# A change to a kernel

A Trainium2 kernel in raw Bass. Each change is traced through the code before it is run; then its result is given, and at the end why.

## The inputs

From the reference program:

~~~python
D_MODEL = 1024
BATCH = 1
SEQ = 256
DEPTH = 2
N_EVEN = (DEPTH + 1) // 2
N_ODD = DEPTH // 2
MLA_HEADS = 8
MLA_Q_RANK = 384
MLA_KV_RANK = 256
MLA_NOPE = 64
MLA_ROPE = 32
MLA_V = 64
MLA_QK = MLA_NOPE + MLA_ROPE
Q_BLOCK = 128
RET_HEADS = 8
RET_DK = 64
RET_DV = 64
RET_CHUNK = 128
RET_DECAY_BASE = 5.0
GLA_HEADS = 4
GLA_DK = 128
GLA_DV = 256
GLA_GATE_RANK = 16
GLA_TAU = 16.0
GLA_CHUNK = 64
D_FF = 2816
CONV_W = 3
ROPE_THETA = 10000.0
EPS = 1e-6
EVEN_SPLIT = (MLA_Q_RANK, MLA_KV_RANK, MLA_ROPE,
              RET_HEADS * RET_DK, RET_HEADS * RET_DK, RET_HEADS * RET_DV, RET_HEADS * RET_DV)
EVEN_IN = MLA_Q_RANK + MLA_KV_RANK + MLA_ROPE + 2 * RET_HEADS * RET_DK + 2 * RET_HEADS * RET_DV
EVEN_OUT = MLA_HEADS * MLA_V + RET_HEADS * RET_DV
ODD_SPLIT = (GLA_HEADS * GLA_DK, GLA_HEADS * GLA_DK, GLA_HEADS * GLA_DV, GLA_HEADS * GLA_DV,
             GLA_GATE_RANK, GLA_GATE_RANK)
ODD_OUT = GLA_HEADS * GLA_DV
GRID_W = 64
CTX_LEN = 256
ATT_HEADS = 8
def setup_inputs(seed=0):
    out = dict(first_inputs(seed))
    for name, value in second_inputs(seed + 1).items():
        if name != "x":
            out[name + "_2"] = value
    return out
def setup_inputs(seed=0):
    import zlib
    import numpy as np
    out = dict(_drawn_inputs(seed))
    spreads = {}
    factors = {'mla_q_norm': 8.0,
     'mla_kv_norm': 8.0,
     'mla_q_head_norm': 8.0,
     'mla_k_head_norm': 8.0,
     'ret_out_norm': 4.107,
     'gla_b_gate_fwd': 3.365,
     'gla_b_gate_bwd': 3.527,
     'gla_out_norm': 3.943,
     'ffn_conv_b': 3.226,
     'norm1_g_2': 7.67,
     'norm2_g_2': 5.42,
     'conv_b_2': 64.0,
     'attn_sink_2': 8.0,
     'g_att_2': 8.0,
     'g_ml_2': 8.0,
     'b_router_2': 6.631,
     'final_g_2': 7.998}
    for name, (base, spread) in spreads.items():
        noise = np.random.default_rng([zlib.crc32(name.encode()), seed]).standard_normal(out[name].shape)
        drawn = base * np.exp(spread * noise) if base else spread * noise
        out[name] = jnp.asarray(drawn.astype(out[name].dtype))
    for name, factor in factors.items():
        out[name] = (out[name] * factor).astype(out[name].dtype)
    return out
~~~

## The kernel

This version passes the check below. Parts that the changes do not touch are left out, as marked.

~~~python
from collections import namedtuple
from contextlib import ExitStack
import numpy as np
import concourse.bass as bass
from concourse import mybir
from concourse.alu_op_type import AluOpType as ALU
ACT = mybir.ActivationFunctionType
AX = mybir.AxisListType
F32 = mybir.dt.float32
I32 = mybir.dt.int32
F32R = mybir.dt.float32r
P = 128
T = 256
TT = T // P
D = 1024
KD = D // P
F = 2816
KF = F // P
EPS = 1e-6
HUGE = 1e30
MH, MQK, MNOPE, MROPE, MV = 8, 96, 64, 32, 64
CQ, CKV = 384, 256
EVEN = dict(cq=0, ckv=384, kr=640, rq=672, rk=1184, rv=1696, rg=2208, end=2720)
ODD = dict(q=0, k=512, v=1024, r=2048, gf=3072, gb=3088, end=3104)
RH, RD = 8, 64
GH, GK, GV, GC, GR, TAU = 4, 128, 256, 64, 16, 16.0
AH, AG, AD = 8, 2, 64
LH, LK, LV = 4, 64, 128
CAP = 15.0
NE = 8
IN2 = dict(q=0, k=512, v=640, conv=768, mv=1280, o=1792, g=2304)
SLOTS = 6
HIS = 3
SLOT = 2048
CPE = KF + KF // 2
# ... lines 36 to 57 left out
Piece = namedtuple("Piece", "name at row0 row1 col0 col1")
NP = KF // 2
NM = 256
def size_of(piece):
    parts = piece if isinstance(piece, list) else [piece]
    return sum((p.row1 - p.row0) * (p.col1 - p.col0) for p in parts) // P
def laid_out(weights, piece):
    parts = piece if isinstance(piece, list) else [piece]
    tiles = [weights[p.name][p.at][p.row0:p.row1, p.col0:p.col1].reshape(-1, P, p.col1 - p.col0) for p in parts]
# ... lines 67 to 122 left out
        self.engine, self.sig, self.order, self.steps, self.told = engine, sig, sig(name), 0, {}
# ... lines 124 to 127 left out
    def tell(self, ins, name):
        ins.then_inc(self.sig(name), 1)
        self.told[name] = self.told.get(name, 0) + 1
        self.engine.wait_ge(self.sig(name), self.told[name])
    def wait(self, name, n):
        self.engine.wait_ge(self.sig(name), n)
def build(nc, A, out):
    ctx = ExitStack()
    with ctx:
# ... lines 137 to 139 left out
        def sig(name):
            if name not in sems:
                sems[name] = ctx.enter_context(nc.semaphore(name))
            return sems[name]
# ... lines 144 to 146 left out
        ring, ring_lo = sb_twice("ring", [P, SLOTS, SLOT])
        ring_hi = sb("ring_hi", [P, HIS, SLOT], F32R)
        res = sb("res", [P, 2, KD, T])
        h, h_lo = sb_twice("h", [P, 2, KD, T])
# ... lines 151 to 160 left out
        ps = ctx.enter_context(nc.psum_tensor("ps", [P, 8, 512], F32))
        def keep(name, n):
            return cst[:, CST[name]:CST[name] + n]
        def col(name, i):
            return cols[:, COLS[name] + i:COLS[name] + i + 1]
# ... lines 166 to 176 left out
        pe_ = area(areaA, 0, TT, EVEN["end"])
        qh = area(areaA, 5440, TT, MH, MQK)
        kv = area(areaA, 6976, TT, MH, 128)
# ... lines 180 to 195 left out
        po = area(areaA, 0, TT, ODD["end"])
# ... lines 197 to 223 left out
        h_hi = area(extra, 0, 2, KD, T)
# ... lines 225 to 237 left out
        sel8, before, slots, slot = (moe_const[:, a:b] for a, b in ((0, NE * P), (NE * P, NE * P + P),
                                                                    (NE * P + P, NE * P + 2 * P),
                                                                    (NE * P + 2 * P, NE * P + 2 * P + 2)))
# ... lines 241 to 254 left out
        chunks = []
        slot_loads = [0] * SLOTS
# ... lines 257 to 262 stand in the diff
            return [(sq, x, d) for sq in range(2 - l) for x in range(LH) for d in range(2)]
        Att = namedtuple("Att", "tag items keys nbuf scale dk")
# ... lines 265 to 274 left out
        def _(pe):
# ... lines 276 to 288 left out
            def chunk(src, n, pattern, **dims):
                i = len(chunks)
                assert n == size_of(src)
                view = ring[:, i % SLOTS, 0:n].rearrange(pattern, **dims)
                slot_loads[i % SLOTS] += 16
                chunks.append([src, ring[:, i % SLOTS, 0:n], None, slot_loads[i % SLOTS]])
# ... lines 295 to 308 stand in the diff
                chunks[-1][2] = (chunk_used, used[0])
# ... lines 310 to 313 left out
            def mm(o, l, r, start=True, stop=True):
                return pe.matmul(o, l, r, start=start, stop=stop, skip_group_check=True)
            def mm3(o, left, right, start, stop):
                mm(o, left(0), right(0), start, False)
                mm(o, left(0), right(1), False, False)
                return mm(o, left(1), right(0), False, stop)
            def sum_squares(tag, halves):
# ... lines 321 to 324 left out
                for k in range(KD):
                    m = mm(ps[:, u.bank, 0:n * T], ones, h[:, 0:n, k, :] if n > 1 else h[:, 0, k, :],
# ... lines 327 to 359 stand in the diff
                for t in tiles:
                    pe.wait_ge(sig("mix_ready"), MIXED[tag] + t + 1)
                    for g in range(2):
                        u = take(tag, "mixT", t, g)
                        for j in range(4):
                            f = 4 * g + j
# ... lines 366 to 372 stand in the diff
                    if halves == 1:
# ... lines 374 to 379 stand in the diff
                        release_with(u)
                    else:
# ... lines 382 to 387 stand in the diff
                        release_with(u)
                us = {}
# ... lines 390 to 474 left out
                filled[0] += n
# ... lines 476 to 483 stand in the diff
                for g, (a, n) in enumerate(((0, 3), (3, 2))):
# ... lines 485 to 552 left out
            transpose_mix("even", mix0, range(TT))
            out_project("even_out", ("w_out_even", 0), 1, 2 * (MIXED["even"] + TT))
# ... lines 555 to 569 stand in the diff
# ... lines 570 to 649 left out
# ... lines 650 to 681 stand in the diff
# ... lines 682 to 687 left out
                for t in both:
                    if t < 2 or l == 0:
                        u = take("aqT", l, t)
                        for j in range(4):
                            src = ro[:, t, j * P:(j + 1) * P] if t < 2 else p2[:, t, j * P:(j + 1) * P]
# ... lines 693 to 727 left out
                pe.wait_ge(sig("proj_act"), PROJ[f"mv{l}"])
                pe.wait_ge(sig("proj_dve"), PROJ[f"mv{l}"])
# ... lines 730 to 747 left out
                for n, (sq, x, d) in enumerate(steps):
# ... lines 749 to 752 left out
                    for t in range(TT):
                        tiles = [i for i, s in enumerate(STILES[sq])
# ... lines 755 to 760 left out
                tiles = both if l == 0 else xs
# ... lines 762 to 770 stand in the diff
# ... lines 771 to 901 left out
        def _(sp):
# ... lines 903 to 907 left out
            for n, (src, view, _, _) in enumerate(chunks):
                if n >= SLOTS:
                    sp.wait_ge(*chunks[n - SLOTS][2])
                end = at + P * size_of(src)
                sp.dma_start(view, A["stream"][at:end].rearrange("(p n) -> p n", p=P)).then_inc(slot_full[n % SLOTS], 16)
                at = end
            def load_expert(pair, n):
                e, c = divmod(n, CPE)
                slot = moe["plan"][n][0]
                sp.dma_start(ring[:, slot, :], A["experts"][pair * 2 + e, c, :, :]).then_inc(slot_full[slot], 16)
            for n in range(SLOTS):
                sp.wait_ge(*chunks[moe["chunk"] + n - SLOTS][2])
# ... lines 920 to 922 left out
            with sp.Fori(0, last) as i:
                for n in range(SLOTS, 2 * CPE + SLOTS):
                    sem, value, per = moe["plan"][n - SLOTS][2]
# ... lines 926 to 928 left out
            for n in range(SLOTS, 2 * CPE):
                sem, value, per = moe["plan"][n - SLOTS][2]
                sp.wait_ge(sem, last * per + value)
# ... lines 932 to 934 left out
# ... lines 935 to 940 stand in the diff
# ... lines 941 to 944 left out
            def split_hidden(n, src, hi, lo):
                pool.wait_ge(sig("ffn_val"), n + 1)
# ... lines 947 to 960 stand in the diff
            pool.dma_start(res[:, 1, :, :], A["ctxT"]).then_inc(sig("ctx_loaded"), 16)
# ... lines 962 to 967 stand in the diff
                for n, (sq, x, d) in enumerate(lsteps(l)):
                    pool.wait_ge(sig("lweights"), 16 * l + n + 1)
                    ns = len(STILES[sq])
# ... lines 971 to 977 stand in the diff
# ... lines 978 to 982 left out
            with pool.Fori(0, n_passes * (NE // 2)) as i:
                for e in range(2):
                    for j in range(NP):
                        n = e * NP + j
                        hi, lo = (v[:, 2 * j:2 * j + 2, :].rearrange("p a b -> p (a b)") for v in hid)
# ... lines 988 to 991 left out
                        pool.tensor_tensor(lo, mturn[:, n % 2, :], hi.bitcast(F32),
                                           ALU.subtract).then_inc(sig("moe_hidden"), 1)
# ... lines 994 to 996 left out
        def look(engine, *key):
            u = uses[key]
            engine.wait_ge(bank_full[u.bank], u.nth + 1)
            return u
        def free(lane, ins, u, name=None):
            ins.then_inc(bank_free[u.bank], 1)
# ... lines 1003 to 1011 stand in the diff
                        ins = copy(dst(t, a - c0, b - c0), ps[:, u.bank, 0:b - a])
                        free(lane, ins, u)
            lane.engine.sem_inc(sig(name), 1)
# ... lines 1015 to 1028 left out
        def _(act):
            L = Lane(act, sig, "act_step")
            def copy(dst, src):
                return act.activation(dst, src, ACT.Copy)
            def rstd(dst, src, n):
                L.step(act.activation(dst, src, ACT.Ln, bias=eps, scale=1.0 / n))
            def norm(tag, n, before):
                act.wait_ge(*before)
                L.tell(act.activation(h[:, 0:n, :, :], res[:, 0:n, :, :], ACT.Square), "squares_ready")
                u = look(act, "norm", tag)
                free(L, act.activation(temp[:, 0:n * T], ps[:, u.bank, 0:n * T], ACT.Ln, bias=eps, scale=1.0 / D), u)
                L.tell(act.activation(temp[:, 0:n * T], temp[:, 0:n * T], ACT.Exp, scale=-0.5), "rstd_ready")
# ... lines 1041 to 1056 left out
            def weights_hi(j):
                n = splits[j]
# ... lines 1059 to 1070 stand in the diff
                u = look(act, "modT", i)
# ... lines 1072 to 1086 left out
            L.wait("angle_ready", 1)
# ... lines 1088 to 1095 stand in the diff
                    L.step(act.activation(spare[:, 0:n], pe_[:, t, a:a + n], ACT.Square,
# ... lines 1097 to 1135 left out
                L.tell(act.activation(decay[:, x % 2, :, :], decay[:, x % 2, :, :], ACT.Exp), "ret_d")
# ... lines 1137 to 1160 stand in the diff
                    u = look(act, "gla_T", t, g)
# ... lines 1162 to 1190 left out
            L.wait("gla_sumsq", 1)
# ... lines 1192 to 1213 stand in the diff
                                           bias=cols[0:4, COLS["b_gates"] + 4 * l + g:COLS["b_gates"] + 4 * l + g + 1],
                                           scale=1.0 / CAP), u)
# ... lines 1216 to 1220 left out
                L.wait("proj_dve", PROJ[f"o{l}"])
# ... lines 1222 to 1245 left out
                L.wait("merge_sumsq", l + 1)
# ... lines 1247 to 1261 stand in the diff
                        if m >= 2:
# ... lines 1263 to 1271 left out
            def gathered(dst, half):
                act.activation(xexp[0][:, dst, 4 * half:4 * half + 4, :].rearrange("p k t -> p (k t)"), ps[:, 2, :],
                               ACT.Copy).then_inc(sig("xexp_hi"), 1)
            def turned(i, n):
                act.wait_ge(sig("moe_turn"), i * (2 * NP) + (n + 1))
                act.wait_ge(sig("moe_hidden"), i * (2 * NP) + (n + 1))
                act.activation(mturn[:, n % 2, :], ps[:, 3, 0:NM], ACT.Copy).then_inc(sig("moe_turned"), 1)
            def expert_hi(i, n):
                s, loaded, _ = moe["plan"][n]
                act.wait_ge(slot_full[s], i * moe["per_slot"][s] + loaded)
                sem, value, per = moe["plan"][n - HIS][2]
                act.wait_ge(sem, i * per + (value if n >= HIS else value - per))
                copy(ring_hi[:, (moe["split"] + n) % HIS, :], ring[:, s, :]).then_inc(sig("weights_hi"), 1)
# ... lines 1285 to 1290 left out
            for half in range(2):
                act.wait_ge(sig("gather_full"), half + 1)
# ... lines 1293 to 1318 left out
        def _(dve):
            L = Lane(dve, sig, "dve_step")
            S, TTN, TS, STT = L.step, dve.tensor_tensor, dve.tensor_scalar, dve.scalar_tensor_tensor
            def copy(dst, src):
                return dve.tensor_copy(dst, src)
# ... lines 1324 to 1326 left out
            def norm(n, gain, shift=None, name="h_ready", split=False):
                norms[0] += 1
                L.wait("rstd_ready", norms[0])
                for i in range(n * KD):
                    hf, k = divmod(i, KD)
                    if shift:
                        if k % 4 == 0:
                            S(TTN(h[:, hf, k:k + 4, :], res[:, hf, k:k + 4, :],
                                  bc(temp[:, hf * T:(hf + 1) * T], 1, [P, 4, T]), ALU.mult))
                        ins = TS(h[:, hf, k, :], h[:, hf, k, :], gain(hf, k), shift(hf, k), ALU.mult, ALU.add)
                    else:
                        ins = STT(out=h[:, hf, k, :], in0=res[:, hf, k, :], scalar=gain(hf, k),
                                  in1=temp[:, hf * T:(hf + 1) * T], op0=ALU.mult, op1=ALU.mult)
                    if split:
                        L.tell(ins, "h_raw")
                    else:
# ... lines 1343 to 1352 stand in the diff
                S(TTN(y1, x1, c, ALU.mult))
# ... lines 1354 to 1399 left out
            def mixT(tag, tiles, gain):
                for t in tiles:
                    for g in range(2):
# ... lines 1403 to 1410 stand in the diff
                                free(L, ins, u, "mixT_ready")
# ... lines 1412 to 1435 left out
            c1 = 6.28125
# ... lines 1437 to 1444 left out
            L.tell(TS(ang, ang, 3.141592, -3.141592, ALU.min, ALU.max), "angle_ready")
# ... lines 1446 to 1453 stand in the diff
                    v = pe_[:, t, a:a + n]
# ... lines 1455 to 1459 left out
            for t in range(TT):
                for g, (a, n) in enumerate(((0, 3), (3, 2))):
                    u = look(dve, "mla_cT", t, g)
                    for j in range(n):
                        gain = col("q_norm", j) if g == 0 else col("kv_norm", j)
# ... lines 1465 to 1530 left out
            for t in range(TT):
                v = mix0[:, t, 512:1024]
# ... lines 1533 to 1549 stand in the diff
# ... lines 1550 to 1554 left out
                for m in range(KF):
# ... lines 1556 to 1560 left out
                    L.tell(STT(out=y[:, 0:T - 1], in0=x[:, 1:T], scalar=w[2], in1=y[:, 0:T - 1],
# ... lines 1562 to 1580 stand in the diff
# ... lines 1581 to 1588 left out
            for i in range(4):
                L.wait("gla_kd", i + 1)
                L.wait("proj_act", PROJ["odd_in"])
# ... lines 1592 to 1632 left out
            for t in range(TT):
                v = po[:, t, 0:1024]
# ... lines 1635 to 1640 stand in the diff
# ... lines 1641 to 1644 left out
            for l in range(2):
                for j, name in ((1, "norm1"), (4, "norm2")):
                    g = cols[:, COLS[name] + 8 * l:COLS[name] + 8 * l + 8]
                    m = mods[:, l, 8 * j:8 * j + 8, :]
                    S(STT(out=m, in0=m, scalar=1.0, in1=bc(g, 2, [P, 8, 2]), op0=ALU.add, op1=ALU.mult))
# ... lines 1650 to 1661 stand in the diff
                    w = [col("conv_w2", 20 * l + 4 * i + c) for i in range(5)]
# ... lines 1663 to 1665 left out
                    for i, o in ((0, -2), (1, -1), (3, 1), (4, 2)):
# ... lines 1667 to 1669 left out
                        if i < 4:
# ... lines 1671 to 1678 stand in the diff
                look(dve, "gates", l, 3)
# ... lines 1680 to 1791 left out
                for t in tiles:
# ... lines 1793 to 1795 left out
# ... lines 1796 to 1804 stand in the diff
                        ins = STT(out=v, in0=ps[:, u.bank, hf * T:(hf + 1) * T], scalar=gated(l, 2, hf, m), in1=v,
# ... lines 1806 to 1808 left out
                        else:
# ... lines 1810 to 1829 stand in the diff
# ... lines 1830 to 1958 left out
    I = {k: _np.asarray(v) for k, v in inputs.items()}
# ... lines 1960 to 1992 left out
~~~

## The check

Each version is built for the chip and then run in the instruction-level simulator with its race detector on. The run must end, and the outputs must be finite and agree with the reference within bounds. A version can fail by a data race, a semaphore race, a deadlock, NaN or inf, wrong values, a read of memory that it has not written, or a refusal by the build. The simulator fills memory that was never written with NaN and refuses most reads of bytes that still belong to an earlier tile.

## Change 1, to the kernel above

~~~diff
--- before.py
+++ after.py
@@ -257,6 +257,7 @@
         splits = []
         used = [0]
         moe, ffn2_down = {}, []
+        first_split = {}
         block = ctx.enter_context(nc.Block())
         STILES = {0: [2, 3, 0, 1], 1: [2, 3]}
         def lsteps(l):
@@ -295,14 +296,13 @@
                 pe.wait_ge(slot_full[i % SLOTS], slot_loads[i % SLOTS])
                 return view
             def split_chunk(src, pattern, **dims):
-                i = len(chunks)
-                assert SLOT == size_of(src)
+                i, n = len(chunks), size_of(src)
                 slot_loads[i % SLOTS] += 16
-                chunks.append([src, ring[:, i % SLOTS, :], None, slot_loads[i % SLOTS]])
+                chunks.append([src, ring[:, i % SLOTS, 0:n], None, slot_loads[i % SLOTS]])
                 splits.append(i)
                 pe.wait_ge(sig("weights_lo"), len(splits))
-                return (ring_hi[:, (len(splits) - 1) % HIS, :].rearrange(pattern, **dims),
-                        ring_lo[:, i % SLOTS, :].rearrange(pattern, **dims))
+                return (ring_hi[:, (len(splits) - 1) % HIS, 0:n].rearrange(pattern, **dims),
+                        ring_lo[:, i % SLOTS, 0:n].rearrange(pattern, **dims))
             def release(ins):
                 ins.then_inc(chunk_used, 1)
                 used[0] += 1
@@ -327,33 +327,45 @@
                            k == 0, k == KD - 1)
                 full(m, u)
             norm_count = [0]
-            def project(tag, w, c0, c1, tiles):
+            hs = (h_hi, h_lo)
+            h_tiles = [0, 0]
+            def h_split(n):
+                h_tiles[:] = [h_tiles[1], h_tiles[1] + n * KD]
+            def wait_h(hf, k):
+                pe.wait_ge(sig("h_lo"), h_tiles[0] + hf * KD + k + 1)
+            def project(tag, w, c0, c1, tiles, first=False):
                 for j, a in enumerate(range(c0, c1, 512)):
                     b = min(a + 512, c1)
                     us = []
                     for half in range(2):
-                        v = chunk(Piece(*w, half * 512, (half + 1) * 512, a, b), 4 * (b - a), "p (k c) -> p k c", k=4)
+                        v = split_chunk(Piece(*w, half * 512, (half + 1) * 512, a, b), "p (k c) -> p k c", k=4)
                         for x, t in enumerate(tiles):
                             if half == 0:
                                 us.append(take(tag, j, t))
                             for k in range(4):
                                 kk = 4 * half + k
-                                m = mm(ps[:, us[x].bank, 0:b - a], h[:, t // 2, kk, (t % 2) * P:(t % 2) * P + P],
-                                       v[:, k, :], kk == 0, kk == KD - 1)
+                                if first and j == 0:
+                                    wait_h(t // 2, kk)
+                                m = mm3(ps[:, us[x].bank, 0:b - a],
+                                        lambda s: hs[s][:, t // 2, kk, (t % 2) * P:(t % 2) * P + P],
+                                        lambda s: v[s][:, k, :], kk == 0, kk == KD - 1)
                             if half == 1:
                                 full(m, us[x])
                         if half == 0:
                             release(m)
                     release_with(us[-1])
             def out_project(tag, w, halves, n):
-                pe.wait_ge(sig("mixT_ready"), n)
+                first_split[tag] = len(splits)
                 for c in range(4):
-                    v = chunk(Piece(*w, 0, D, c * 256, (c + 1) * 256), SLOT, "p (k c) -> p k c", k=8)
+                    v = split_chunk(Piece(*w, 0, D, c * 256, (c + 1) * 256), "p (k c) -> p k c", k=8)
                     for m2 in range(2):
                         u = take(tag, 2 * c + m2)
                         for k in range(KD):
-                            m = mm(ps[:, u.bank, 0:halves * T], v[:, k, m2 * P:(m2 + 1) * P],
-                                   h[:, 0:2, k, :] if halves > 1 else h[:, 0, k, :], k == 0, k == KD - 1)
+                            if c == 0 and m2 == 0 and k in (0, 4):
+                                pe.wait_ge(sig("mixT_ready"), n - (k == 0))
+                            m = mm3(ps[:, u.bank, 0:halves * T], lambda s: v[s][:, k, m2 * P:(m2 + 1) * P],
+                                    lambda s: hs[s][:, 0:2, k, :] if halves > 1 else hs[s][:, 0, k, :],
+                                    k == 0, k == KD - 1)
                         full(m, u)
                     release_with(u)
             def transpose_mix(tag, src, tiles):
@@ -366,7 +378,8 @@
                             m = pe.transpose(ps[:, u.bank, j * P:(j + 1) * P], src[:, t, f * P:(f + 1) * P], ident)
                         full(m, u)
             def ffn(tag, wa, wb, wd, halves, first_bank):
-                hs = (h_hi, h_lo)
+                first_split[tag] = len(splits)
+                h_split(halves)
                 for m0 in range(KF):
                     src = [Piece(*w, 0, D, c0 + m0 * P, c0 + (m0 + 1) * P) for w, c0 in (wa, wb)]
                     v = split_chunk(src, "p (k a c) -> p k a c", k=8, a=2)
@@ -374,6 +387,8 @@
                         u = take(tag, "up", m0, bank=m0 % 4)
                         for a in range(2):
                             for k in range(KD):
+                                if m0 == 0 and a == 0:
+                                    wait_h(0, k)
                                 m = mm3(ps[:, u.bank, a * T:(a + 1) * T], lambda s: v[s][:, k, a, :],
                                         lambda s: hs[s][:, 0, k, :], k == 0, k == KD - 1)
                         full(m, u)
@@ -382,6 +397,8 @@
                         for a in range(2):
                             u = take(tag, "up", m0, a, bank=2 * (m0 % 2) + a)
                             for k in range(KD):
+                                if m0 == 0 and a == 0:
+                                    wait_h(1, k)
                                 m = mm3(ps[:, u.bank, :], lambda s: v[s][:, k, a, :], lambda s: hs[s][:, 0:2, k, :],
                                         k == 0, k == KD - 1)
                             full(m, u)
@@ -476,8 +493,9 @@
             pe.wait_ge(sig("cond_ready"), 1)
             fill(FILL["start"])
             sum_squares("even", [0])
-            pe.wait_ge(sig("h_ready"), 1)
-            project("even_in", ("w_in_even", 0), 0, EVEN["end"], range(TT))
+            first_split["even_in"] = len(splits)
+            h_split(1)
+            project("even_in", ("w_in_even", 0), 0, EVEN["end"], range(TT), True)
             fill(FILL["latents"])
             for t in range(TT):
                 pe.wait_ge(sig("mla_c"), t + 1)
@@ -555,15 +573,14 @@
             def first_ffn(l):
                 fill(FILL[f"ffn{l}"])
                 sum_squares(f"ffn{l}", [0])
-                pe.wait_ge(sig("h_ready"), 2 + 2 * l)
-                pe.wait_ge(sig("h_lo"), KD * (l + 1))
                 up = ("ffn_w_up", l)
                 ffn(f"ffn{l}", (up, 0), (up, F), ("ffn_w_down", l), 1, 4)
             first_ffn(0)
             fill(FILL["odd"])
             sum_squares("odd", [0])
-            pe.wait_ge(sig("h_ready"), 3)
-            project("odd_in", ("w_in_odd", 0), 0, ODD["end"], range(TT))
+            first_split["odd_in"] = len(splits)
+            h_split(1)
+            project("odd_in", ("w_in_odd", 0), 0, ODD["end"], range(TT), True)
             pe.wait_ge(sig("proj_act"), PROJ["odd_in"])
             pe.wait_ge(sig("proj_dve"), PROJ["odd_in"])
             for t in range(TT):
@@ -650,32 +667,34 @@
             turn[1] = 8
             for l in range(2):
                 sum_squares(f"n1_{l}", [0, 1])
-                pe.wait_ge(sig("h_ready"), 5 + 2 * l)
                 w = ("w_in_2", l)
                 xs, both = range(TT), range(4)
-                project(f"q{l}", w, 0, 512, both if l == 0 else xs)
-                project(f"kv{l}", w, 512, 768, both)
+                first_split[f"in{l}"] = len(splits)
+                h_split(2)
+                project(f"q{l}", w, 0, 512, both if l == 0 else xs, True)
+                project(f"kv{l}", w, 512, 768, both, l == 1)
                 for c in range(2):
-                    v = chunk(Piece(*w, 0, D, 768 + c * 256, 768 + (c + 1) * 256), SLOT, "p (k c) -> p k c", k=8)
+                    v = split_chunk(Piece(*w, 0, D, 768 + c * 256, 768 + (c + 1) * 256), "p (k c) -> p k c", k=8)
                     for m2 in range(2):
                         u = take("conv", l, 2 * c + m2)
                         for k in range(KD):
                             if l == 0 or c == 1:
-                                m = mm(ps[:, u.bank, :], v[:, k, m2 * P:(m2 + 1) * P], h[:, :, k, :],
-                                       k == 0, k == KD - 1)
+                                m = mm3(ps[:, u.bank, :], lambda s: v[s][:, k, m2 * P:(m2 + 1) * P],
+                                        lambda s: hs[s][:, :, k, :], k == 0, k == KD - 1)
                             else:
-                                m = mm(ps[:, u.bank, 0:T], v[:, k, m2 * P:(m2 + 1) * P], h[:, 0, k, :],
-                                       k == 0, k == KD - 1)
+                                m = mm3(ps[:, u.bank, 0:T], lambda s: v[s][:, k, m2 * P:(m2 + 1) * P],
+                                        lambda s: hs[s][:, 0, k, :], k == 0, k == KD - 1)
                         full(m, u)
                     release_with(u)
                 project(f"mv{l}", w, 1280, 1792, both)
                 project(f"o{l}", w, 1792, 2304, both if l == 0 else xs)
-                v = chunk(Piece(*w, 0, D, 2304, 2320), 128, "p (k c) -> p k c", k=8)
+                v = split_chunk(Piece(*w, 0, D, 2304, 2320), "p (k c) -> p k c", k=8)
                 u = take("gT", l)
                 for t in both:
                     for k in range(KD):
-                        m = mm(ps[:, u.bank, 16 * t:16 * t + 16], h[:, t // 2, k, (t % 2) * P:(t % 2) * P + P],
-                               v[:, k, :], k == 0, k == KD - 1)
+                        m = mm3(ps[:, u.bank, 16 * t:16 * t + 16],
+                                lambda s: hs[s][:, t // 2, k, (t % 2) * P:(t % 2) * P + P],
+                                lambda s: v[s][:, k, :], k == 0, k == KD - 1)
                 full(m, u)
                 release_with(u)
                 pe.wait_ge(sig("gT"), l + 1)
@@ -762,9 +781,9 @@
                 transpose_mix(f"mix{l}", mix2, tiles)
                 out_project(f"out{l}", ("w_out_2", l), 2 if l == 0 else 1, 2 * (MIXED[f"mix{l}"] + len(tiles)))
                 sum_squares(f"n2_{l}", [0, 1] if l == 0 else [0])
-                pe.wait_ge(sig("h_ready"), 6 + 2 * l)
-                if l == 0:
-                    pe.wait_ge(sig("h_lo"), 4 * KD)
+                if l == 1:
+                    pe.wait_ge(sig("h_ready"), 8)
+                else:
                     ffn("ffn2", (("ffn_w1_2", 0), 0), (("ffn_w3_2", 0), 0), ("ffn_w2_2", 0), 2, 4)
             us = []
             for t in range(TT):
@@ -935,6 +954,15 @@
         def _(pool):
             C = A["consts"]
             pool.dma_start(posi, A["pos"]).then_inc(sig("pos_loaded"), 16)
+            rested = [0]
+            def h_rest(n):
+                for i in range(n * KD):
+                    hf, k = divmod(i, KD)
+                    pool.wait_ge(sig("h_hi"), rested[0] + i + 1)
+                    pool.tensor_tensor(h_lo[:, hf, k, :], h[:, hf, k, :], h_hi[:, hf, k, :].bitcast(F32),
+                                       ALU.subtract).then_inc(sig("h_lo"), 1)
+                rested[0] += n * KD
+            h_rest(1)
             pool.wait_ge(sig("mla_qT"), 4)
             pool.dma_start(areaA[:, 5440:6464], C[:, CST["relp"]:CST["relp"] + 1024]).then_inc(sig("rel_loaded"), 16)
             pool.wait_ge(sig("residual"), 1)
@@ -947,14 +975,10 @@
                 pool.tensor_tensor(hi, src, ones[:, 0:1].broadcast_to([P, hi.shape[-1]]), ALU.mult).then_inc(sig("hidden_hi"), 1)
                 pool.wait_ge(sig("hidden_hi"), n + 1)
                 pool.tensor_tensor(lo, src, hi.bitcast(F32), ALU.subtract).then_inc(sig("hidden_ready"), 1)
-            def h_rest(n, first):
-                for i in range(n * KD):
-                    hf, k = divmod(i, KD)
-                    pool.wait_ge(sig("h_hi"), first + i + 1)
-                    pool.tensor_tensor(h_lo[:, hf, k, :], h[:, hf, k, :], h_hi[:, hf, k, :].bitcast(F32),
-                                       ALU.subtract).then_inc(sig("h_lo"), 1)
             for l in range(2):
-                h_rest(1, KD * l)
+                if l:
+                    h_rest(1)
+                h_rest(1)
                 for m in range(KF):
                     split_hidden(KF * l + m, fval[:, m % 2, :], g1[0][:, m, :], g1[1][:, m, :])
             pool.wait_ge(sig("mod_done"), 1)
@@ -962,6 +986,7 @@
             pool.wait_ge(sig("residual"), 4)
             pool.dma_start(areaB[:, 5120:5632], C[:, CST["wmask"]:CST["wmask"] + 512]).then_inc(sig("wmask"), 16)
             for l in range(2):
+                h_rest(2)
                 pool.wait_ge(sig("att_done"), l + 1)
                 pool.dma_start(areaB[:, 2048:3072], C[:, CST["lmask"]:CST["lmask"] + 1024]).then_inc(sig("lmask"), 16)
                 pool.wait_ge(sig("lmask"), 16 * (l + 1))
@@ -971,7 +996,7 @@
                     own = lp[n % 2][:, ns - 2:ns, :]
                     pool.tensor_tensor(own, own, lmask[:, d, :, :], ALU.mult).then_inc(sig("lp"), 1)
                 if l == 0:
-                    h_rest(2, 2 * KD)
+                    h_rest(2)
                     for m in range(KF):
                         if m >= 4:
                             pool.wait_ge(*chunks[ffn2_down[0] + (m - 4) // 2][2])
@@ -1003,9 +1028,10 @@
             lane.engine.wait_ge(bank_free[u.bank], u.nth + 1)
             if name:
                 lane.engine.sem_inc(sig(name), 1)
-        def evacuate(lane, copy, tag, c0, c1, tiles, mine, dst, name):
+        def evacuate(lane, copy, ahead, first, last, tag, c0, c1, tiles, mine, dst, name):
             for j, a in enumerate(range(c0, c1, 512)):
                 b = min(a + 512, c1)
+                ahead(min(first + 2 * j + 4, last))
                 for t in tiles:
                     if t % 2 == mine:
                         u = look(lane.engine, tag, j, t)
@@ -1059,12 +1085,28 @@
                 act.wait_ge(slot_full[n % SLOTS], chunks[n][3])
                 if j >= HIS:
                     act.wait_ge(*chunks[splits[j - HIS]][2])
-                L.tell(copy(ring_hi[:, j % HIS, :], ring[:, n % SLOTS, :]), "weights_hi")
-            def h_rounded(n, first):
+                size = size_of(chunks[n][0])
+                L.tell(copy(ring_hi[:, j % HIS, 0:size], ring[:, n % SLOTS, 0:size]), "weights_hi")
+            his, rounded = [0], [0]
+            def hi_upto(n):
+                while his[0] < n:
+                    weights_hi(his[0])
+                    his[0] += 1
+            def h_rounded(n):
                 for i in range(n * KD):
                     hf, k = divmod(i, KD)
-                    L.wait("h_raw", first + i + 1)
+                    L.wait("h_raw", rounded[0] + i + 1)
                     L.tell(copy(h_hi[:, hf, k, :], h[:, hf, k, :]), "h_hi")
+                rounded[0] += n * KD
+            def mixT_hi(tag, tiles, gain):
+                for t in tiles:
+                    for g in range(2):
+                        u = look(act, tag, "mixT", t, g)
+                        for j in range(4):
+                            f = 4 * g + j
+                            dst, src = h_hi[:, t // 2, f, (t % 2) * P:(t % 2 + 1) * P], ps[:, u.bank, j * P:(j + 1) * P]
+                            scale = 1.0 if gain(f) is None else gain(f)
+                            L.tell(act.activation(dst, src, ACT.Copy, scale=scale), "mixT_hi")
             filled = [0]
             def turned_mod(i):
                 l, c = divmod(i, MOD_PIECES // 2)
@@ -1088,8 +1130,11 @@
             L.step(act.activation(sin, ang, ACT.Sin))
             L.tell(act.activation(cos, ang, ACT.Sin, scale=0.5), "sin_ready")
             fill(FILL["start"])
+            j = first_split["even_in"]
+            hi_upto(j + 2)
             norm("even", 1, (sig("x_loaded"), 16))
-            evacuate(L, copy, "even_in", 0, EVEN["end"], range(TT), 0, lambda t, a, b: pe_[:, t, a:b], "proj_act")
+            h_rounded(1)
+            evacuate(L, copy, hi_upto, j, j + 12, "even_in", 0, EVEN["end"], range(TT), 0, lambda t, a, b: pe_[:, t, a:b], "proj_act")
             L.wait("proj_dve", PROJ["even_in"])
             for t in range(TT):
                 for i, (a, n) in enumerate(((0, CQ), (CQ, CKV))):
@@ -1137,24 +1182,31 @@
             L.wait("ret_sumsq", 1)
             rstd(stat[:, 0:16], stat[:, 0:16], RD)
             L.tell(act.activation(stat[:, 0:16], stat[:, 0:16], ACT.Exp, scale=-0.5), "ret_rstd")
+            def project_out(tag, mix, tiles, gain):
+                j = first_split[tag]
+                hi_upto(j + 2)
+                mixT_hi(mix, tiles, gain)
+                hi_upto(j + 4)
             fill(FILL["even_mix"])
+            project_out("even_out", "even", range(TT), lambda f: col("ret_g", f - 4) if f >= 4 else None)
             def ffn1(l):
                 fill(FILL[f"ffn{l}"])
-                j = l * CPE
-                weights_hi(j)
-                weights_hi(j + 1)
+                j = first_split[f"ffn{l}"]
+                hi_upto(j + 2)
                 norm(f"ffn{l}", 1, (sig("residual"), 1 + 2 * l))
-                h_rounded(1, KD * l)
+                h_rounded(1)
                 for m in range(CPE):
-                    if m + 2 < CPE:
-                        weights_hi(j + m + 2)
+                    hi_upto(j + min(m + 3, CPE))
                     if m < KF:
                         L.wait("conv1", KF * l + m + 1)
                         L.tell(act.activation(fsil[:, m % 2, 0:T], fconv[:, m % 2, 0:T], ACT.Silu), "silu1")
             ffn1(0)
             fill(FILL["odd"])
+            j = first_split["odd_in"]
+            hi_upto(j + 2)
             norm("odd", 1, (sig("residual"), 2))
-            evacuate(L, copy, "odd_in", 0, ODD["end"], range(TT), 0, lambda t, a, b: po[:, t, a:b], "proj_act")
+            h_rounded(1)
+            evacuate(L, copy, hi_upto, j, j + 14, "odd_in", 0, ODD["end"], range(TT), 0, lambda t, a, b: po[:, t, a:b], "proj_act")
             L.wait("proj_dve", PROJ["odd_in"])
             for t in range(TT):
                 for g in range(2):
@@ -1192,22 +1244,27 @@
             rstd(stat[:, 0:8], stat[:, 0:8], GV)
             L.tell(act.activation(stat[:, 0:8], stat[:, 0:8], ACT.Exp, scale=-0.5), "gla_rstd")
             fill(FILL["odd_mix"])
+            project_out("odd_out", "odd", range(TT), lambda f: col("gla_g", f))
             ffn1(1)
             turned_mod(MOD_PIECES - 1)
             act.sem_inc(sig("mod_done"), 1)
             for l in range(2):
                 if l == 0:
                     L.wait("ctx_loaded", 16)
+                j = first_split[f"in{l}"]
+                hi_upto(j + 2)
                 norm(f"n1_{l}", 2, (sig("residual"), 4 + 2 * l))
+                h_rounded(2)
                 before, after = in_stages(l)
-                for tag, a, b, tiles, dst in before:
-                    evacuate(L, copy, tag, a, b, tiles, 0, dst, "proj_act")
+                for i, (tag, a, b, tiles, dst) in enumerate(before):
+                    evacuate(L, copy, hi_upto, j + 2 * i, j + 11, tag, a, b, tiles, 0, dst, "proj_act")
                 for c in range(4):
+                    hi_upto(j + 7 + c // 2)
                     L.wait("conv2", 4 * l + c + 1)
                     v = conv[:, c, :] if l == 0 or c >= 2 else conv[:, c, 0:T]
                     L.tell(act.activation(v, v, ACT.Silu), "conv_done")
-                for tag, a, b, tiles, dst in after:
-                    evacuate(L, copy, tag, a, b, tiles, 0, dst, "proj_act")
+                for i, (tag, a, b, tiles, dst) in enumerate(after):
+                    evacuate(L, copy, hi_upto, j + 6 + 2 * i, j + 11, tag, a, b, tiles, 0, dst, "proj_act")
                 for g in range(4):
                     u = look(act, "gates", l, g)
                     free(L, act.activation(gates[0:4, g, :], ps[0:4, u.bank, :], ACT.Tanh,
@@ -1247,15 +1304,15 @@
                 rstd(stat[:, 0:16], stat[:, 0:16], LV)
                 rstd(stat[:, 16:20], stat[:, 16:20], 512)
                 L.tell(act.activation(stat[:, 0:20], stat[:, 0:20], ACT.Exp, scale=-0.5), "merge_rstd")
+                project_out(f"out{l}", f"mix{l}", range(4) if l == 0 else range(TT),
+                            lambda f: col("g_att", 4 * l + f) if f < 4 else col("g_ml", 4 * l + f - 4))
                 if l == 0:
-                    weights_hi(2 * CPE)
-                    weights_hi(2 * CPE + 1)
+                    hi_upto(first_split["ffn2"] + 2)
                 norm(f"n2_{l}", 2 - l, (sig("residual"), 5 + 2 * l))
                 if l == 0:
-                    h_rounded(2, 2 * KD)
+                    h_rounded(2)
                     for m in range(CPE):
-                        if m + 2 < CPE:
-                            weights_hi(2 * CPE + m + 2)
+                        hi_upto(first_split["ffn2"] + min(m + 3, CPE))
                         if m >= KF:
                             continue
                         u = look(act, "ffn2", "up", m, 0)
@@ -1343,10 +1400,15 @@
                         S(ins)
                 dve.sem_inc(sig(name), 1)
             def weights_lo(j):
-                s = splits[j] % SLOTS
+                s, n = splits[j] % SLOTS, size_of(chunks[splits[j]][0])
                 L.wait("weights_hi", j + 1)
-                L.tell(TTN(ring_lo[:, s, :], ring[:, s, :], ring_hi[:, j % HIS, :].bitcast(F32), ALU.subtract),
+                L.tell(TTN(ring_lo[:, s, 0:n], ring[:, s, 0:n], ring_hi[:, j % HIS, 0:n].bitcast(F32), ALU.subtract),
                        "weights_lo")
+            los, turned = [0], [0]
+            def lo_upto(n):
+                while los[0] < n:
+                    weights_lo(los[0])
+                    los[0] += 1
             def rope(x1, x2, y1, y2, c, s, t1, t2):
                 S(TTN(t1, x1, s, ALU.mult))
                 S(TTN(t2, x2, s, ALU.mult))
@@ -1403,8 +1465,15 @@
                         u = look(dve, tag, "mixT", t, g)
                         for j in range(4):
                             f = 4 * g + j
-                            dst, src = h[:, t // 2, f, (t % 2) * P:(t % 2 + 1) * P], ps[:, u.bank, j * P:(j + 1) * P]
-                            ins = copy(dst, src) if gain(f) is None else TS(dst, src, gain(f), None, ALU.mult)
+                            at = (slice(None), t // 2, f, slice((t % 2) * P, (t % 2 + 1) * P))
+                            src, hi = ps[:, u.bank, j * P:(j + 1) * P], h_hi[at].bitcast(F32)
+                            turned[0] += 1
+                            L.wait("mixT_hi", turned[0])
+                            if gain(f) is None:
+                                ins = TTN(h_lo[at], src, hi, ALU.subtract)
+                            else:
+                                ins = STT(out=h_lo[at], in0=src, scalar=gain(f), in1=hi, op0=ALU.mult,
+                                          op1=ALU.subtract)
                             if j < 3:
                                 S(ins)
                             else:
@@ -1446,8 +1515,10 @@
             L.wait("sin_ready", 1)
             S(TTN(cos, cos, cos, ALU.mult))
             S(TS(cos, cos, -2.0, 1.0, ALU.mult, ALU.add))
-            norm(1, lambda hf, k: col("mix_even", k))
-            evacuate(L, copy, "even_in", 0, EVEN["end"], range(TT), 1, lambda t, a, b: pe_[:, t, a:b], "proj_dve")
+            j = first_split["even_in"]
+            lo_upto(j + 2)
+            norm(1, lambda hf, k: col("mix_even", k), split=True)
+            evacuate(L, copy, lo_upto, j, j + 12, "even_in", 0, EVEN["end"], range(TT), 1, lambda t, a, b: pe_[:, t, a:b], "proj_dve")
             L.wait("mla_c_rstd", 1)
             for t in range(TT):
                 for i, (a, n) in enumerate(((0, CQ), (CQ, CKV))):
@@ -1533,17 +1604,18 @@
                 v3 = v.rearrange("p (a b) -> p a b", a=8)
                 S(TTN(v3, v3, bc(stat[:, 8 * t:8 * t + 8], 2, [P, 8, 64]), ALU.mult))
                 L.tell(TTN(v, v, pe_[:, t, EVEN["rg"]:EVEN["end"]], ALU.mult), "mix_ready")
+            lo_upto(first_split["even_out"] + 2)
             mixT("even", range(TT), lambda f: col("ret_g", f - 4) if f >= 4 else None)
             def add_out(tag):
                 for m in range(KD):
+                    lo_upto(first_split[tag] + min(m // 2 + 3, 4))
                     u = look(dve, tag, m)
                     free(L, TTN(res[:, 0, m, :], ps[:, u.bank, 0:T], res[:, 0, m, :], ALU.add), u)
                 dve.sem_inc(sig("residual"), 1)
             add_out("even_out")
             def ffn1(l):
-                j = l * CPE
-                weights_lo(j)
-                weights_lo(j + 1)
+                j = first_split[f"ffn{l}"]
+                lo_upto(j + 2)
                 norm(1, lambda hf, k: col("ffn", 8 * l + k), split=True)
                 def product(m):
                     u = uses[f"ffn{l}", "up", m]
@@ -1562,19 +1634,20 @@
                                op0=ALU.mult, op1=ALU.add), "conv1")
                     if m:
                         product(m - 1)
-                    weights_lo(j + m + 2)
+                    lo_upto(j + m + 3)
                 product(KF - 1)
-                for m in range(KF + 2, CPE):
-                    weights_lo(j + m)
+                lo_upto(j + CPE)
                 for q in range(4):
                     u = look(dve, f"ffn{l}", "down", 0, q)
                     v = res[:, 0, 2 * q:2 * q + 2, :].rearrange("p a b -> p (a b)")
                     free(L, TTN(v, ps[:, u.bank, :], v, ALU.add), u)
                 dve.sem_inc(sig("residual"), 1)
             ffn1(0)
-            norm(1, lambda hf, k: col("mix_odd", k))
+            j = first_split["odd_in"]
+            lo_upto(j + 2)
+            norm(1, lambda hf, k: col("mix_odd", k), split=True)
             S(dve.memset(gA, 0.0))
-            evacuate(L, copy, "odd_in", 0, ODD["end"], range(TT), 1, lambda t, a, b: po[:, t, a:b], "proj_dve")
+            evacuate(L, copy, lo_upto, j, j + 14, "odd_in", 0, ODD["end"], range(TT), 1, lambda t, a, b: po[:, t, a:b], "proj_dve")
             for t in range(TT):
                 u = look(dve, "gla_gT", t)
                 free(L, copy(gaT[0:GR, :, t * P:(t + 1) * P],
@@ -1635,6 +1708,7 @@
                 v3 = v.rearrange("p (a b) -> p a b", a=4)
                 S(TTN(v3, v3, bc(stat[:, 4 * t:4 * t + 4], 2, [P, 4, GV]), ALU.mult))
                 L.tell(TTN(v, v, po[:, t, ODD["r"]:ODD["r"] + 1024], ALU.mult), "mix_ready")
+            lo_upto(first_split["odd_out"] + 2)
             mixT("odd", range(TT), lambda f: col("gla_g", f))
             add_out("odd_out")
             ffn1(1)
@@ -1650,12 +1724,15 @@
             def gated(l, j, hf, m):
                 return mods[:, l, 8 * j + m, hf:hf + 1]
             for l in range(2):
-                norm(2, lambda hf, k: gated(l, 1, hf, k), lambda hf, k: gated(l, 0, hf, k))
+                j = first_split[f"in{l}"]
+                lo_upto(j + 2)
+                norm(2, lambda hf, k: gated(l, 1, hf, k), lambda hf, k: gated(l, 0, hf, k), split=True)
                 L.tell(dve.memset(vaug[:, :, :, LV:LV + 1], 1.0), "vaug_ones")
                 before, after = in_stages(l)
-                for tag, a, b, tiles, dst in before:
-                    evacuate(L, copy, tag, a, b, tiles, 1, dst, "proj_dve")
+                for i, (tag, a, b, tiles, dst) in enumerate(before):
+                    evacuate(L, copy, lo_upto, j + 2 * i, j + 11, tag, a, b, tiles, 1, dst, "proj_dve")
                 for c in range(4):
+                    lo_upto(j + 7 + c // 2)
                     u = look(dve, "conv", l, c)
                     x = ps[:, u.bank, :].rearrange("p (a b) -> p a b", a=2)
                     y = conv[:, c, :].rearrange("p (a b) -> p a b", a=2)
@@ -1671,8 +1748,8 @@
                             S(ins)
                         else:
                             free(L, ins, u, "conv2")
-                for tag, a, b, tiles, dst in after:
-                    evacuate(L, copy, tag, a, b, tiles, 1, dst, "proj_dve")
+                for i, (tag, a, b, tiles, dst) in enumerate(after):
+                    evacuate(L, copy, lo_upto, j + 6 + 2 * i, j + 11, tag, a, b, tiles, 1, dst, "proj_dve")
                 u = look(dve, "gT", l)
                 free(L, copy(gT, ps[:, u.bank, 0:64].rearrange("p (a b) -> p a b", a=4)), u, "gT")
                 L.wait("proj_act", PROJ[f"kv{l}"])
@@ -1796,9 +1873,11 @@
                     S(TTN(v, v, p2[:, t, 768:1280], ALU.mult))
                     v = mix2[:, t, 0:512]
                     L.tell(TS(v, v, stat[:, 16 + t:17 + t], None, ALU.mult), "mix_ready")
+                lo_upto(first_split[f"out{l}"] + 2)
                 mixT(f"mix{l}", tiles, lambda f: col("g_att", 4 * l + f) if f < 4 else col("g_ml", 4 * l + f - 4))
                 nh = 2 - l
                 for m in range(KD):
+                    lo_upto(first_split[f"out{l}"] + min(m // 2 + 3, 4))
                     u = look(dve, f"out{l}", m)
                     for hf in range(nh):
                         v = res[:, hf, m, :]
@@ -1810,20 +1889,18 @@
                             free(L, ins, u)
                 dve.sem_inc(sig("residual"), 1)
                 if l == 0:
-                    weights_lo(2 * CPE)
-                    weights_lo(2 * CPE + 1)
+                    lo_upto(first_split["ffn2"] + 2)
                 norm(nh, lambda hf, k: gated(l, 4, hf, k), lambda hf, k: gated(l, 3, hf, k), split=l == 0)
                 if l == 0:
                     for m in range(CPE):
                         if m >= KF:
-                            if m + 2 < CPE:
-                                weights_lo(2 * CPE + m + 2)
+                            lo_upto(first_split["ffn2"] + min(m + 3, CPE))
                             continue
                         u = look(dve, "ffn2", "up", m, 1)
                         ug = uses["ffn2", "up", m, 0]
                         dve.wait_ge(bank_free[ug.bank], ug.nth + 1)
                         free(L, TTN(g2[:, m, :], ps[:, u.bank, :], fsil[:, m % 2, :], ALU.mult), u, "ffn_val")
-                        weights_lo(2 * CPE + m + 2)
+                        lo_upto(first_split["ffn2"] + m + 3)
                     for hf in range(2):
                         for q in range(4):
                             u = look(dve, "ffn2", "down", hf, q)
~~~

### Trace

1. Hunks in order.
   - `first_split` is added.
   - `split_chunk` accepts any size `n`.
   - `project`, `out_project`, the `conv` loop and `gT` go from `mm` on `h` to `mm3` on `hs = (h_hi, h_lo)` with split weights.
   - `wait_h` replaces the `h_ready` waits and the bulk `h_lo` waits.
   - Pool's `h_rest` moves up and counts with `rested`.
   - `evacuate` gains `ahead`, `first` and `last`.
   - ACT gains `hi_upto`, `mixT_hi` and `project_out`, and `h_rounded` counts with `rounded`.
   - DVE gains `lo_upto`. `mixT` now writes `h_lo`, and more norms pass `split=True`.

2. Is `first_split` set before it is read? PE's body is traced first; `chunks` already relies on that order. Printed writers are `"even_in"`, `"odd_in"`, `f"in{l}"`, and the tags inside `out_project` and `ffn`. The `odd_out` call is in left-out lines.

3. Sizes. A 512-row by 512-column piece holds 2048 elements per partition, which is SLOT. The last even group (2720-2560=160) gives 640, the last odd group (32 columns) gives 128, and the gate piece gives 128. `weights_hi`, `weights_lo` and the PE views all cut to the same `0:n`, so no unwritten tail is read.

4. Split counts. `even_in` has 6 groups by 2 halves = 12, matching `j + 12`. `odd_in` has 7 by 2 = 14, matching `j + 14`. `in{l}` has q 2, kv 2, conv 2, mv 2, o 2 and gate 1 = 11, matching `j + 11`. Each `out` has 4 and each `ffn` has CPE=33.

5. Can `ahead` deadlock against HIS=3? At group g the last split prepared is first+2g+3, whose `weights_hi` waits for the release of first+2g, the first half of group g.
   - That half needs its own split, prepared at group g-1 or by `hi_upto(j + 2)`, and banks that earlier groups freed on both engines.
   - g=0: split first+3 waits for first, whose `release(m)` needs no evacuation of group 0.
   - Middle, g=3: first+9 waits for first+6, prepared at g=2.
   - Last even, g=5: the bound is clamped to 12, and splits 10 and 11 were prepared at g=3.
   - DVE runs the same bounds behind `weights_hi`. No cycle.

6. The `in{l}` stage. q's evacuation prepares to j+4 and kv's to j+6. Conv c=0 prepares j+7, where split j+6 waits for j+3. Conv c=2 prepares j+8, where split j+7 waits for j+4, already finished with conv c=1. mv prepares to j+10, where split j+9 waits for j+6, mv's first half. o prepares j+11. Each consumer's splits are ready one stage earlier. The body of `in_stages` is left out; PE's printed order matches this.

7. `out_project`. `hi_upto(j + 2)` precedes `mixT_hi`, and `hi_upto(j + 4)` follows. Split j+3 needs release j, which needs `mixT_ready`, which DVE produces after `lo_upto(j+2)`. DVE then asks for j+3 at m=0 and j+4 at m=2, after m=0 and m=1 came from piece j. It closes.

8. `mixT_ready`. There is one increment per (t,g), t outermost. At k=0 PE waits n-1: every g=0 bank, covering f 0..3. At k=4 it waits n. Before that increment DVE waited for `mixT_hi` on each j, so `h_hi` is covered too.

9. Running counts of h tiles.
   - DVE split norms: even 8, ffn0 8, odd 8, ffn1 8, n1_0 16, n2_0 16, n1_1 16.
   - ACT `h_rounded` has the same list. Pool runs `h_rest(1)`, ffn0, then `if l:` odd, ffn1, then 2, 2 (l==0), 2: the same.
   - PE `h_split`: 1,1,1,1,2,2,2, so starts are 0,8,16,24,32,48,64.
   - For in1, q over `xs` waits only half 0, and kv with `first` = `l == 1` waits half 1. For in0, q over `both` waits all 16.

10. Does Pool's early `h_rest(1)` block something needed earlier? Before it stands the `posi` DMA; behind it is the `mla_qT` wait, which is later work. Lines 941-944 are left out, after the `residual` wait.

11. Removed waits. `h_ready` at 1, 2, 3, 4, 5, 6 and 7 is covered by h_raw to h_hi to h_lo. The l=1 `n2` norm has `split=l == 0` false, and its `wait_ge(sig("h_ready"), 8)` stays.

12. Overwrites of `h_hi` and `h_lo`. `mixT_hi` starts after `look` on a transpose that PE issued behind all projections; the Trainium skill states matmuls complete in program order. PE had waited on all `h_lo`, so Pool's reads are over. Each later Square waits on `residual`, which DVE raises after the last product bank. This holds even if `h_lo` shares bytes with `h`. Who else uses `extra` is left out.

13. ring_hi going into the expert loop. `expert_hi` at i=0, n<HIS waits on `slot_full` and on `moe_down` at 1, 2 and 3, which PE raises with three `sem_inc`s, while out1 has just used ring_hi. ACT reaches it after `norm("n2_1")`, behind `residual` 7, so PE has finished out1. Closed.

14. PSUM in `mixT`. ACT copies j, tells `mixT_hi`, then copies j+1, while DVE, released by `L.wait("mixT_hi", turned[0])`, reads columns j of the same `u.bank`. Nothing orders DVE's read of j against ACT's read of j+1.
   - The Trainium skill states that ScalarE and VectorE reads of one bank and quadrant at once collide, reads against reads included, so this is a genuine hazard on silicon.
   - In the check both are reads, at disjoint columns, of finished data; no byte is written by one and touched by the other. DVE frees the bank only after its last read, itself behind ACT's fourth copy.
   - Whether the detector counts two reads as a bank conflict is not shown.

15. Legality and values. ACT and DVE may read PSUM, and DVE's STT takes one PSUM tensor plus SBUF `hi`. Pool's operands are all SBUF. `mm3` keeps hi·hi, hi·lo and lo·hi with start only at kk=0. The gT groups run one after another in their bank, so a later start clears no open group. Precision stays near fp32.

16. Weighing. Counts, splits, waits and reuse close on the printed lines. The riskiest new access is the shared mixT bank in step 14: its data order is closed by `L.wait("mixT_hi", turned[0])`, leaving only two concurrent reads. If the detector counts those, the failure would be B; the hidden lifetimes in `extra` are the second risk. A pass is the likelier forecast.

Verdict before the run: it passes the check (chance of passing: 62 in 100).

### Result

The version failed with a data race.

~~~text
PsumBankConflict: PSUM bank conflict (core 0): DVE READ(ps) and the earlier Activation READ(ps) both use PSUM bank 1, partitions 0-31, and nothing orders them: the earlier instruction is Activation instruction #158 and engine DVE is only synchronized with Activation instructions through #155.
Prior Instruction I-14772 : ACT Activation wait:S[mixT_hi]>=3 out=[dt.float32r@extra_set+768:[[4096, 128], [1, 128]]] in=[dt.float32@ps_set+896:[[4096, 128], [1, 128]], 0, 1, 0] func=ActivationFunctionType.Copy  update:S[mixT_hi]++1
Current Instruction I-18047 : DVE TensorTensor wait:S[mixT_hi]>=1 out=[dt.float32r@h_r_50_set:[[4096, 128], [1, 128]]] in=[dt.float32@ps_set+512:[[4096, 128], [1, 128]], dt.float32@extra_set:[[4096, 128], [1, 128]]] op=AluOpType.subtract  update:S[dve_step]++1
~~~

## Trying a fix

Step 14 found it. `ps_set+896` is ACT's j=3 read of bank 1, `ps_set+512` DVE's j=0 read, released by `mixT_hi>=1`, so synchronized only through #155 while ACT runs #158. DVE must await all four copies before touching the bank.

~~~diff
--- before.py
+++ after.py
@@ -1464,10 +1464,10 @@
                     for g in range(2):
                         u = look(dve, tag, "mixT", t, g)
+                        turned[0] += 4
+                        L.wait("mixT_hi", turned[0])
                         for j in range(4):
                             f = 4 * g + j
                             at = (slice(None), t // 2, f, slice((t % 2) * P, (t % 2 + 1) * P))
                             src, hi = ps[:, u.bank, j * P:(j + 1) * P], h_hi[at].bitcast(F32)
-                            turned[0] += 1
-                            L.wait("mixT_hi", turned[0])
                             if gain(f) is None:
                                 ins = TTN(h_lo[at], src, hi, ALU.subtract)
~~~

DVE starts on a bank only after ACT's fourth read of it has completed, and ACT moves on to the next group's bank, so the two never share one. ACT's four copies wait on nothing from DVE in that group, so no cycle arises, and the counts still rise by 4 per group. The remaining risk is a fault that the early stop hid, above all the left-out users of `extra` under `h_hi`. A pass is more likely than not. Chance of passing: 68 in 100.

The patched version passed the check.

The run confirms that one wait for all four copies ahead of DVE's first read clears the conflict; nothing left out under `extra` failed in it, and the patched version was not run on a chip. It cures the fault: DVE's subtractions no longer overlap ACT's copies inside a bank. "DVE must await all four copies" is too strong: the two engines could also take turns in the bank, ACT's copy of j+1 waiting until DVE's read of j is done.

## Why change 1 failed

The rule that decides the case comes from the Trainium skill's PSUM page: two engines on one bank × quadrant at once collide, reads against reads and disjoint columns included. Before the change DVE was the only reader of a mixT bank.

A chip would be exposed too: that page measured ScalarE-read with VectorE-read raising `PSUM_COLLISION`, with mostly wrong data for colliding reads. This kernel on a chip: not run.

The trace in hindsight. Step 14 found the hazard, cited the rule that read-read pairs collide, and then let it go: "Whether the detector counts two reads as a bank conflict is not shown." The rule it cited already makes two reads a conflict, so it pointed to a failure. Step 16 repeated the mistake with "leaving only two concurrent reads".

The order was also looser than j against j+1: DVE's j=0 is unordered against ACT's j=1, 2 and 3.

Step 5 has a wrong count: splits 10 and 11 are prepared at g=4, where the bound 8+4=12 just meets the limit; g=3 stops at a bound of 10. Its no-cycle result for the last group still holds.

To carry over. When a change makes two engines access one PSUM bank × quadrant, order each access of one engine against each access of the other, whether one engine finishes first or they take turns; disjoint columns and read-only use do not make the overlap safe.
